# A change to a kernel

A Trainium2 kernel in Tile. Each change is traced through the code before it is run; then its result is given, and at the end why.

## The reference

~~~python
import jax, jax.numpy as jnp
from jax import lax
import numpy as np
D_MODEL = 1024
BATCH = 1
SEQ = 512
DEPTH = 2
N_META = 16
N_A_LAYERS = DEPTH // 2
N_B_LAYERS = DEPTH - N_A_LAYERS
POOL_WINDOWS = (2, 4, 8, 16)
POOL_GROUP = D_MODEL // len(POOL_WINDOWS)
SB_HEADS = 16
SB_HEAD_DIM = D_MODEL // SB_HEADS
Q_BLOCK = 128
PEER_HEADS = 8
PEER_N_KEYS = 128
PEER_N_EXPERTS = PEER_N_KEYS * PEER_N_KEYS
PEER_TOPK = 16
PEER_QUERY_DIM = 256
PEER_HALF = PEER_QUERY_DIM // 2
PEER_CHUNK = 16
EPS = 1e-6
kernel_name = "yoco_pool_stickbreak_peer"
def rmsnorm(x, g):
    xf = x.astype(jnp.float32)
    y = xf * lax.rsqrt(jnp.mean(xf * xf, axis=-1, keepdims=True) + EPS)
    return (y * g.astype(jnp.float32)).astype(x.dtype)
def pool_mixer(h, w_pool, scale):
    L = h.shape[1]
    hf = h.astype(jnp.float32)
    pos = jnp.arange(L)
    outs = []
    for g, w in enumerate(POOL_WINDOWS):
        hg = hf[..., g * POOL_GROUP:(g + 1) * POOL_GROUP]
        c = jnp.cumsum(hg, axis=1)
        c_prev = jnp.pad(c, ((0, 0), (w, 0), (0, 0)))[:, :L]
        cnt = jnp.minimum(pos + 1, w).astype(jnp.float32)[None, :, None]
        pooled = ((c - c_prev) / cnt - hg).astype(h.dtype)
        outs.append(jnp.einsum('bsc,cd->bsd', pooled, w_pool[g]))
    return jnp.concatenate(outs, axis=-1) * scale
def stick_breaking(q, k, v):
    B, L, H, dh = q.shape
    pad = (-L) % Q_BLOCK
    Lp = L + pad
    nblk = Lp // Q_BLOCK
    pw = ((0, 0), (pad, 0), (0, 0), (0, 0))
    qb = jnp.pad(q, pw).reshape(B, nblk, Q_BLOCK, H, dh).transpose(1, 0, 3, 2, 4)
    kp = jnp.pad(k, pw).transpose(0, 2, 1, 3)
    vp = jnp.pad(v, pw).transpose(0, 2, 1, 3)
    key_pos = jnp.arange(Lp)
    key_real = key_pos >= pad
    scale = SB_HEAD_DIM ** -0.5
    def block(args):
        q_blk, i = args
        q_pos = i * Q_BLOCK + jnp.arange(Q_BLOCK)
        z = jnp.einsum('bhqd,bhkd->bhqk', q_blk, kp,
                       preferred_element_type=jnp.float32) * scale
        valid = (key_pos[None, :] < q_pos[:, None]) & key_real[None, :]
        log_keep = jnp.where(valid, jax.nn.log_sigmoid(-z), 0.0)
        after = lax.cumsum(log_keep, axis=3, reverse=True) - log_keep
        log_w = jax.nn.log_sigmoid(z) + after
        wgt = jnp.where(valid, jnp.exp(log_w), 0.0)
        return jnp.einsum('bhqk,bhkd->bqhd', wgt.astype(v.dtype), vp)
    out = lax.map(block, (qb, jnp.arange(nblk)))
    out = out.transpose(1, 0, 2, 3, 4).reshape(B, Lp, H * dh)
    return out[:, pad:]
def peer(h, w_query, sub_keys, u, v):
    B, L, D = h.shape
    nchunk = L // PEER_CHUNK
    hc = h.reshape(B, nchunk, PEER_CHUNK, D).transpose(1, 0, 2, 3)
    def chunk(hx):
        q = jnp.einsum('btd,dq->btq', hx, w_query).reshape(
            B, PEER_CHUNK, PEER_HEADS, 2, PEER_HALF)
        s = jnp.einsum('bthpc,hpnc->bthpn', q, sub_keys,
                       preferred_element_type=jnp.float32)
        top_s, top_i = lax.top_k(s, PEER_TOPK)
        cand_s = (top_s[..., 0, :, None] + top_s[..., 1, None, :]).reshape(
            B, PEER_CHUNK, PEER_HEADS, PEER_TOPK * PEER_TOPK)
        cand_i = (top_i[..., 0, :, None] * PEER_N_KEYS + top_i[..., 1, None, :]).reshape(
            B, PEER_CHUNK, PEER_HEADS, PEER_TOPK * PEER_TOPK)
        best_s, best_pos = lax.top_k(cand_s, PEER_TOPK)
        expert = jnp.take_along_axis(cand_i, best_pos, axis=-1)
        gate = jax.nn.softmax(best_s, axis=-1)
        u_sel = jnp.take(u, expert, axis=0)
        v_sel = jnp.take(v, expert, axis=0)
        act = jax.nn.gelu(jnp.einsum('btd,bthkd->bthk', hx, u_sel,
                                     preferred_element_type=jnp.float32), approximate=False)
        return jnp.einsum('bthk,bthkd->btd', (gate * act).astype(h.dtype), v_sel)
    y = lax.map(chunk, hc)
    return y.transpose(1, 0, 2, 3).reshape(B, L, D)
def setup_inputs(seed: int = 0) -> dict:
    key = jax.random.key(seed)
    ks = jax.random.split(key, 16)
    f = jnp.float32
    D = D_MODEL
    nrm = lambda k, shape, s: jax.random.normal(k, shape, f) * s
    return {
        "x": jax.random.normal(ks[0], (BATCH, SEQ, D), f),
        "meta_tokens": nrm(ks[1], (N_META, D), 1.0),
        "norm_mix": 1.0 + nrm(ks[2], (DEPTH, D), 0.02),
        "norm_ffn": 1.0 + nrm(ks[3], (DEPTH, D), 0.02),
        "pool_w": nrm(ks[4], (N_A_LAYERS, len(POOL_WINDOWS), POOL_GROUP, POOL_GROUP), POOL_GROUP ** -0.5),
        "pool_scale": 0.5 + nrm(ks[5], (N_A_LAYERS, D), 0.05),
        "kv_norm": 1.0 + nrm(ks[6], (D,), 0.02),
        "w_kv": nrm(ks[7], (D, 2 * D), D ** -0.5),
        "k_norm": 1.0 + nrm(ks[8], (SB_HEAD_DIM,), 0.02),
        "w_q": nrm(ks[9], (N_B_LAYERS, D, D), D ** -0.5),
        "q_norm": 1.0 + nrm(ks[10], (N_B_LAYERS, SB_HEAD_DIM), 0.02),
        "w_o": nrm(ks[11], (N_B_LAYERS, D, D), D ** -0.5),
        "peer_wq": nrm(ks[12], (DEPTH, D, PEER_HEADS * PEER_QUERY_DIM), D ** -0.5),
        "peer_keys": nrm(ks[13], (DEPTH, PEER_HEADS, 2, PEER_N_KEYS, PEER_HALF), PEER_HALF ** -0.5),
        "peer_u": nrm(ks[14], (DEPTH, PEER_N_EXPERTS, D), D ** -0.5),
        "peer_v": nrm(ks[15], (DEPTH, PEER_N_EXPERTS, D), 0.25),
    }
def reference(x, meta_tokens, norm_mix, norm_ffn, pool_w, pool_scale, kv_norm, w_kv, k_norm,
              w_q, q_norm, w_o, peer_wq, peer_keys, peer_u, peer_v):
    B = x.shape[0]
    meta = jnp.broadcast_to(meta_tokens[None].astype(x.dtype), (B, N_META, D_MODEL))
    h = jnp.concatenate([meta, x], axis=1)
    L = h.shape[1]
    k_sh = None
    v_sh = None
    for layer in range(DEPTH):
        hn = rmsnorm(h, norm_mix[layer])
        if layer < N_A_LAYERS:
            mix = pool_mixer(hn, pool_w[layer], pool_scale[layer])
        else:
            j = layer - N_A_LAYERS
            q = jnp.einsum('bld,de->ble', hn, w_q[j]).reshape(B, L, SB_HEADS, SB_HEAD_DIM)
            q = rmsnorm(q, q_norm[j])
            mix = jnp.einsum('ble,ed->bld', stick_breaking(q, k_sh, v_sh), w_o[j])
        h = h + mix
        h = h + peer(rmsnorm(h, norm_ffn[layer]), peer_wq[layer], peer_keys[layer],
                     peer_u[layer], peer_v[layer])
        if layer == N_A_LAYERS - 1:
            kv = jnp.einsum('bld,de->ble', rmsnorm(h, kv_norm), w_kv)
            k_sh = rmsnorm(kv[..., :D_MODEL].reshape(B, L, SB_HEADS, SB_HEAD_DIM), k_norm)
            v_sh = kv[..., D_MODEL:].reshape(B, L, SB_HEADS, SB_HEAD_DIM)
    return h[:, N_META:]
_drawn_inputs = setup_inputs
def setup_inputs(seed=0):
    import zlib
    import numpy as np
    out = dict(_drawn_inputs(seed))
    spreads = {}
    factors = {'norm_mix': 2.785, 'kv_norm': 3.449, 'k_norm': 6.424, 'q_norm': 6.15}
    for name, (base, spread) in spreads.items():
        noise = np.random.default_rng([zlib.crc32(name.encode()), seed]).standard_normal(out[name].shape)
        drawn = base * np.exp(spread * noise) if base else spread * noise
        out[name] = __import__('jax').numpy.asarray(drawn.astype(out[name].dtype))
    for name, factor in factors.items():
        out[name] = (out[name] * factor).astype(out[name].dtype)
    return out
~~~

## The kernel

This version passes the check below. Parts that the changes do not touch are left out, as marked.

~~~python
from contextlib import ExitStack
import concourse.bass as bass
import concourse.tile as tile
from concourse import mybir
from concourse._compat import with_exitstack
# ... lines 6 to 11 stand in the diff
AF = mybir.ActivationFunctionType
ALU = mybir.AluOpType
AX = mybir.AxisListType
PSUM = bass.MemoryType.PSUM
DRAM = bass.MemoryType.DRAM
P = 128
D = 1024
KC = D // P
S = 512
NT = S // P
NM = 16
H = 8
NK = 128
TK = 16
NE = NK * NK
AH = 16
DH = 64
# ... lines 29 to 34 stand in the diff
ALAG = 3
JG = 4
# ... lines 37 to 49 stand in the diff
    nc = tc.nc
    v, sc, pe, gp, sy = nc.vector, nc.scalar, nc.tensor, nc.gpsimd, nc.sync
    cp = ctx.enter_context(tc.tile_pool(name="cp", bufs=1, reuse_waits="tile"))
    dram = ctx.enter_context(tc.tile_pool(name="dram", bufs=1, reuse_waits="tile", space=DRAM))
    def const(shape, dt, name):
# ... lines 55 to 60 stand in the diff
    iota_b = const([P, TK], BF, "iota_b")
    own = const([P, AH], F32, "own")
    rr = const([P, H, NM], F32, "rr")
    gkv = const([P, KC], F32, "gkv")
    gmx = const([P, KC], F32, "gmx")
    mhalf = const([P, 8], F32, "mhalf")
    gp.memset(mhalf, -0.5)
    hx = [const([P, D], F32, f"hx{i}") for i in range(NT)]
    hm = const([P, D], F32, "hm")
    sy.dma_start(hm, meta)
    sy.dma_start(hx[0], x[0, :P, :])
    dense = [i for i in range(NT) if i not in GATHERED]
# ... lines 73 to 83 stand in the diff
    n_lo = const([P, KC, S + NM], F32R, "n_lo")
    def bcast_row(t, row):
        n = row.shape[-1]
        sy.dma_start(t, bass.AP(tensor=row.tensor, offset=row.offset, ap=[[0, P], [1, n]]))
    def rstd_of(pool, t, junk="junk"):
        junk = pool.tile([P, D], BF, name=junk)
        ss = pool.tile([P, 2], F32, name="ss")
        sc.activation(junk, t, AF.Square, accum_out=ss[:, 0:1])
        gp.tensor_scalar(ss[:, 1:2], ss[:, 0:1], 1.0 / D, EPS, ALU.mult, ALU.add)
        r = pool.tile([P, 1], F32, name="rstd")
        return r, gp.tensor_tensor(r, ss[:, 1:2], mhalf[:, :1], ALU.pow)
    def norm_split(pool, psp, i, t, gain=None, xn=None, dst=None, pt_name="pt", junk="junk"):
        hi, lo, c0, n = dst or (n_hi, n_lo, i * P, P if i < NT else NM)
# ... lines 97 to 99 left out
        if gain is None:
            v.tensor_scalar(xn, t, r, None, ALU.mult)
        else:
            v.scalar_tensor_tensor(xn, t, r, gain, ALU.mult, ALU.mult)
        for b in range(2):
            pt = psp.tile([P, 4, P], F32, name=pt_name, bufs=2)
            for k in range(4):
                kk = 4 * b + k
                pe.transpose(pt[:, k, :n], xn[:n, kk * P:(kk + 1) * P], ident[:n, :n])
            hs = hi[:, 4 * b:4 * b + 4, c0:c0 + n]
            sc.activation(hs, pt[:, :, :n], AF.Copy)
            v.tensor_sub(lo[:, 4 * b:4 * b + 4, c0:c0 + n], pt[:, :, :n], hs.bitcast(F32))
        return ready
    def mm3(ps, whi, wlo, xhi, xlo, kc):
        for k in range(kc):
            pe.matmul(ps, whi(k), xhi(k), start=k == 0, stop=False)
            pe.matmul(ps, whi(k), xlo(k), start=False, stop=False)
            last = pe.matmul(ps, wlo(k), xhi(k), start=False, stop=k == kc - 1)
        return last
    def pool_mixer(gain, normed):
        with tc.tile_pool(name="pm", bufs=1, reuse_waits="tile") as s1, \
                tc.tile_pool(name="pm2", bufs=2, reuse_waits="tile") as sp, \
                tc.tile_pool(name="pmps", bufs=2, reuse_waits="tile", space=PSUM) as psp:
            gt = s1.tile([P, KC], F32, name="gmix")
            sy.dma_start(gt, bass.AP(tensor=norm_mix.tensor, offset=norm_mix.offset, ap=[[1, P], [P, KC]]))
            iota_f = s1.tile([P, P], F32, name="iota_f")
# ... lines 126 to 132 stand in the diff
                v.tensor_scalar(pj, pi, n, None, op)
                pf = s1.tile([P, 1], F32, name=name)
                v.tensor_copy(pf, pj)
                if name == "head":
                    for g in range(2):
                        v.tensor_scalar(own[:, 8 * g:8 * g + 8], iota_f[:, :8], pf, None, ALU.is_equal)
                else:
                    v.tensor_scalar(rr, iota_f[:, :NM].unsqueeze(1).to_broadcast([P, H, NM]), pf, None,
                                    ALU.is_equal)
            pw = s1.tile([P, 4, 2, 256], F32, name="pw")
            sy.dma_start(pw, pool_w[0].rearrange("g (c p) d -> p g c d", p=P))
            scale = s1.tile([P, D], F32, name="pscale")
            bcast_row(scale, pool_scale[0])
            for i in range(1, NT):
                sy.dma_start(hx[i], x[0, i * P:(i + 1) * P, :])
            bcast_row(gain, norm_ffn[0])
            for t, src in ((gkv, kv_norm), (gmx, norm_mix[1])):
                sy.dma_start(t, bass.AP(tensor=src.tensor, offset=src.offset, ap=[[1, P], [P, KC]]))
            def band(name, n, cols, shift):
                b = s1.tile([P, 4, cols], F32, name=name)
                for gi in range(4):
                    w = 2 << gi
                    gp.memset(b[:n, gi], 1.0 / w)
                    gp.affine_select(out=b[:n, gi], in_=b[:n, gi], pattern=[[-1, cols]], compare_op=ALU.is_ge,
                                     fill=0.0, base=w - 1 - shift, channel_multiplier=1)
                return b
            def causal(b, n, cols):
                gp.affine_select(out=b[:n], in_=b[:n], pattern=[[0, 4], [1, cols]], compare_op=ALU.is_ge,
                                 fill=0.0, base=0, channel_multiplier=-1)
                v.tensor_sub(b[:n], b[:n], ident[:n, :cols].unsqueeze(1).to_broadcast([n, 4, cols]))
            first = s1.tile([P, 4, NM], F32, name="first")
# ... lines 164 to 182 left out
            def pre(i):
                t = hm if i == NT else hx[i]
                r, _ = rstd_of(sp, t)
                xms[i] = sp.tile([P, D], F32, name="xm", bufs=NT + 1)
                v.tensor_scalar(xms[i], t, r, None, ALU.mult)
            def mixed(i, t, before_i):
# ... lines 189 to 191 left out
                for b in range(2):
                    pt = psp.tile([P, 4, P], F32, name="pp")
                    for k in range(4):
                        kk = 4 * b + k
                        ks = slice(kk * P, (kk + 1) * P)
                        now = main if i < NT else first
                        pe.matmul(pt[:, k, :n], xn[:n, ks], now[:n, kk // 2, :], start=True, stop=prev is None,
                                  skip_group_check=True)
                        if prev is not None:
                            m = NM if i == 0 else P
                            before = tail_m if i == 0 else tail
                            pe.matmul(pt[:, k, :NM], prev[:m, ks], before[:m, kk // 2, :], start=False, stop=True,
                                      skip_group_check=True)
                    if i < NT:
                        sc.activation(pooled[:, 4 * b:4 * b + 4], pt, AF.Copy)
                    else:
                        sc.activation(pooled[:, 4 * b:4 * b + 4].rearrange("p k (h t) -> p k h t", t=NM),
                                      pt[:, :, :NM].unsqueeze(2).to_broadcast([P, 4, H, NM]), AF.Copy)
                for half in range(2):
                    ps = psp.tile([P, 512], F32, name="pmix")
                    for gg in range(2):
                        gi = 2 * half + gg
                        for c in range(2):
                            pe.matmul(ps[:, gg * 256:(gg + 1) * 256], pooled[:, 2 * gi + c, :], pw[:, gi, c, :],
                                      start=c == 0, stop=c == 1)
                    cs = slice(half * 512, (half + 1) * 512)
                    v.tensor_add(t[:, cs], t[:, cs], ps)
            def normalized(i):
# ... lines 220 to 234 stand in the diff
            for i in range(2, NT):
                mixed(i, hx[i], i - 1)
                normalized(i - 1)
    def peer(layer, with_meta, gain, hn_nat, kp, up, finish):
        gathered = list(GATHERED)
        gout = gouts[layer]
        aout = [dram.tile([P, ND], F32, name=f"aout{layer}_{j}") for j in range(NK)]
        SM = S + NM if with_meta else S
        hi, lo = n_hi, n_lo
        with ExitStack() as cl:
            psu = cl.enter_context(tc.tile_pool(name="psu", bufs=2, reuse_waits="tile", space=PSUM))
            gr = cl.enter_context(tc.tile_pool(name="gr", bufs=1, reuse_waits="tile"))
            vmark, amark, pmark, todo = [], [], [], []
            def load_w(src):
                w = up.tile([P, KC, P], F32, name="w32", bufs=W32)
                sy.dma_start(w, src)
                whi = up.tile([P, KC, P], F32R, name="w_hi", bufs=2)
                wlo = up.tile([P, KC, P], F32R, name="w_lo", bufs=2)
                amark.append(sc.activation(whi, w, AF.Copy))
                vmark.append(v.tensor_sub(wlo, w, whi.bitcast(F32)))
                return w, whi, wlo
            ahead = {}
            def drained(g):
                while True:
                    try:
                        next(g)
                    except StopIteration as e:
                        return e.value
            def weight(key, following=None):
                for kk in (key, following):
                    if kk is not None and kk not in ahead:
                        src = peer_ut if kk[0] == "u" else peer_wq
                        ahead[kk] = load_w(src[layer, kk[1]])
                return ahead.pop(key)
            def u_parts(j, spill, following=None):
                w, whi, wlo = weight(("u", j), following)
                ps = psu.tile([P, S], F32, name="psu")
                n = 0
                for k in range(KC):
                    for a, b, st, en in ((whi, hi, k == 0, False), (whi, lo, False, False),
                                         (wlo, hi, False, k == KC - 1)):
                        m = pe.matmul(ps[:, :ND], a[:, k, :], b[:, k, :ND], start=st, stop=en)
                        n += 1
                        if n == 3 * KC:
                            pmark.append(m)
                        elif n * UPARTS % (3 * KC) == 0:
                            yield
                ac = up.tile([P, ND], F32, name="ac", bufs=FRONT + 2)
                sc.activation(ac, ps[:, :ND], AF.Gelu)
                if spill:
                    sc.dma_start(aout[j], ac)
                return ac
            def u_step(j, spill, following=None):
                return drained(u_parts(j, spill, following))
            to_scatter = []
# ... lines 290 to 304 stand in the diff
                                  reason="gates")
            def scatter(count):
                for _ in range(min(count, len(to_scatter))):
                    h, n, at, gate = to_scatter.pop(0)
                    x = gp.indirect_dma_start(out=gout, out_offset=bass.IndirectOffsetOnAxis(ap=at, axis=0),
                                              in_=gate, in_offset=None, compute_op=ALU.add)
                    if issued:
                        after(x, issued[0], sync=False)
                    issued.append(x)
                    earlier = placed[n, h - 1] if h else cleared[layer]
                    for e in earlier:
                        after(x, e)
                    tc.declare_no_dep(x.ins, group=f"gates{layer}", keep=[e.ins for e in earlier],
                                      reason="one head's slots of a token are distinct experts")
                    tc.add_to_no_dep_group(f"gates{layer}", x.ins)
                    placed.setdefault((n, h), []).append(x)
            def gather_rows(i, h, i1, i2, gate, ns, acc, first):
                ef = gr.tile([P, TK], F32, name="ef", bufs=2)
                v.tensor_scalar(ef, i1, float(NK), float(layer * NE), ALU.mult, ALU.add)
                ei = gr.tile([P, TK], I32, name=f"ei{i}_{h}")
                v.tensor_add(ei, ef, i2)
                todo.extend((i, ei[:, q:q + 1], gate[:, q:q + 1], acc, first and q == 0) for q in range(ns))
            def row_steps():
                flight = []
                def fetch():
                    item = todo.pop(0)
                    row = gr.tile([P, 2 * D], F32, name="row", bufs=NROW)
                    x = gp.indirect_dma_start(out=row, out_offset=None, in_=peer_uv,
# ... lines 333 to 337 left out
                while todo or flight:
# ... lines 339 to 341 left out
                    row, i, _, gate, acc, first = flight.pop(0)
# ... lines 343 to 351 left out
                    wt = gr.tile([P, 1], F32, name="gwt", bufs=2)
# ... lines 353 to 360 left out
            def row_step():
                if not stepping:
                    if not todo:
                        return False
                    stepping.append(row_steps())
                if next(stepping[0], 0):
                    return True
                stepping.clear()
                return row_step()
            with ExitStack() as c1:
                tp = c1.enter_context(tc.tile_pool(name="tp", bufs=1, reuse_waits="tile"))
                ps1 = c1.enter_context(tc.tile_pool(name="ps1", bufs=2, reuse_waits="tile", space=PSUM))
# ... lines 373 to 382 left out
                def select(tmp, outp, tag, tvi, tii, nh):
# ... lines 384 to 403 left out
                    v.scalar_tensor_tensor(a, shifted(3), 2.0, s4, ALU.subtract, ALU.max)
                    v.scalar_tensor_tensor(a, shifted(2), 8.0, a, ALU.subtract, ALU.max)
                    v.scalar_tensor_tensor(a, shifted(1), 24.0, a, ALU.subtract, ALU.max)
                    v.tensor_scalar(u, a, 2.0, 48.0, ALU.mult, ALU.add)
                    v.tensor_scalar(w, a, 4.0, 32.0, ALU.mult, ALU.add)
                    v.tensor_tensor(u, u, w, ALU.min)
                    v.tensor_scalar(w, a, 8.0, 16.0, ALU.mult, ALU.add)
                    v.tensor_tensor(u, u, w, ALU.min)
                    v.scalar_tensor_tensor(u, a, 16.0, u, ALU.mult, ALU.min)
                    vmark.append(v.tensor_sub(b, bp, u))
                    tib = tmp.tile([P, nh, 2, TK], BF, name=f"tib{nh}")
                    v.tensor_copy(tib, tii)
                    for half, sel in ((0, a), (1, b)):
                        oh = tmp.tile([P, ns, TK], BF, name=f"oh{nh}")
                        v.tensor_tensor(oh, iota_b.unsqueeze(1).to_broadcast([P, ns, TK]),
                                        sel.unsqueeze(2).to_broadcast([P, ns, TK]), ALU.is_equal)
                        o4 = oh.rearrange("p (h s) a -> p h s a", h=nh)
                        v.tensor_tensor(o4, o4, tib[:, :, half, :].unsqueeze(2).to_broadcast([P, nh, TK, TK]),
                                        ALU.mult)
                        ir = tmp.tile([P, ns], F32, name=f"i{half}_{nh}", bufs=2)
                        v.tensor_reduce(ir, oh, AX.X, ALU.add)
                        res.append(ir)
                    b3 = bv.rearrange("p (h s) -> p h s", h=nh)
                    dd, gate = st("dd"), outp.tile([P, ns], F32, name=f"{tag}gate")
                    v.tensor_tensor(dd.rearrange("p (h s) -> p h s", h=nh), b3,
                                    b3[:, :, 0:1].to_broadcast([P, nh, TK]), ALU.subtract)
                    sc.activation(dd, dd, AF.Exp)
                    sm = tmp.tile([P, NT], F32, name="sm")[:, :nh]
                    v.tensor_reduce(sm, dd.rearrange("p (h s) -> p h s", h=nh), AX.X, ALU.add)
                    v.reciprocal(sm, sm)
                    v.tensor_tensor(gate.rearrange("p (h s) -> p h s", h=nh),
# ... lines 435 to 440 stand in the diff
                with ExitStack() as cq:
                    qp = cq.enter_context(tc.tile_pool(name="qp", bufs=1, reuse_waits="tile"))
                    keys = qp.tile([P, 2 * H, NK], F32, name="keys")
                    sy.dma_start(keys, peer_keys[layer])
                    if with_meta:
                        zq = qp.tile([P, 2 * H, H, NM], F32, name="zq")
                        psq = cq.enter_context(tc.tile_pool(name="psq", bufs=2, reuse_waits="tile", space=PSUM))
                        gp.memset(zq, 0.0)
                    plan = []
                    nu = 0
                    for _ in range(LEAD[layer]):
                        plan.append(("u", nu))
                        nu += 1
                    for h in range(H):
                        plan += [("w", 2 * h), ("w", 2 * h + 1)]
                        td += WQ_DVE
                        tu += WQ_PE[layer]
                        while tu < td and h > 0:
                            plan.append(("u", nu))
                            nu += 1
                            tu += ucost
                    plan.append(("u", nu))
                    plan.reverse()
                    while plan[-1][0] == "u":
                        u_step(plan.pop()[1], True, plan[-1])
                        j0 += 1
                    norm_split(gr, ps1, NT - 1, hx[NT - 1], gain, hn_nat[NT - 1], pt_name="ps1", junk="prod")
                    ym = kp.tile([P, D], F32, name="gain") if with_meta else None
                    for h in range(H):
                        qts = []
                        for pp in range(2):
# ... lines 472 to 475 left out
                            if with_meta:
# ... lines 477 to 483 left out
                                sc.activation(qt[:, :half], ps[:, :half], AF.Copy)
                                sc.activation(qt[:, half:], ps2[:, :S - half], AF.Copy)
                                sc.activation(zq[:, hp, h, :], ps2[:, S - half:], AF.Copy)
                            else:
                                mm3(ps, lambda k: whi[:, k, :], lambda k: wlo[:, k, :],
                                    lambda k: hi[:, k, :S], lambda k: lo[:, k, :S], KC)
                                sc.activation(qt, ps, AF.Copy)
                            qts.append(qt)
                        tv = qp.tile([P, NT, 2, TK], F32, name="tv", bufs=2)
                        ti = qp.tile([P, NT, 2, TK], U32, name="ti", bufs=2)
                        for i2 in range(0, NT, 2):
                            pss = ps1.tile([P, 2, 2, NK], F32, name="ps1")
                            for ii in range(2):
                                for pp in range(2):
                                    pe.matmul(pss[:, ii, pp, :], qts[pp][:, (i2 + ii) * P:(i2 + ii + 1) * P],
                                              keys[:, 2 * h + pp, :], start=True, stop=True)
                            s = qp.tile([P, 2, 2, NK], F32, name="s", bufs=3)
                            sc.activation(s, pss, AF.Copy)
                            for ii in range(2):
                                for pp in range(2):
                                    top16(qp, s[:, ii, pp, :], NK, tv[:, i2 + ii, pp, :], ti[:, i2 + ii, pp, :])
                        while len(plan) > 1 and plan[-1][0] == "u":
                            u_step(plan.pop()[1], True, plan[-1])
# ... lines 507 to 513 stand in the diff
                    if with_meta:
                        pss = ps1.tile([P, 2, 2, NK], F32, name="ps1")
                        for pp in range(2):
                            for h in range(H):
                                pe.matmul(pss[:, 0, pp, :], zq[:, 2 * h + pp].rearrange("p g t -> p (g t)"),
                                          keys[:, 2 * h + pp, :], start=h == 0, stop=h == H - 1)
                        s = qp.tile([P, 2, 2, NK], F32, name="s", bufs=3)
                        sc.activation(s[:, 0], pss[:, 0], AF.Copy)
                        for pp in range(2):
# ... lines 523 to 544 stand in the diff
                order += [("u", j) for j in late[:FRONT]]
                for q in range(max(len(late) + 1 - FRONT, len(early), len(late))):
                    if q + FRONT < len(late):
                        order.append(("u", late[q + FRONT]))
                    if q < len(early):
                        order.append(("v", early[q]))
                    if q < len(late):
                        order.append(("v", late[q]))
                vs = [j for k, j in order if k == "v"]
                kept = {}
                def v_step(j):
                    r0 = layer * NE + j * NK
                    v32 = vp.tile([P, D], F32, name="v32", bufs=V32)
                    sy.dma_start(v32, peer_uv[r0:r0 + NK, D:])
                    if j in kept:
                        ac = kept.pop(j)
                    else:
                        ac = vp.tile([P, ND], F32, name="ac2", bufs=3)
# ... lines 563 to 571 stand in the diff
                    vlo = vp.tile([P, D], F32R, name="v_lo")
# ... lines 573 to 579 stand in the diff
                    vmark.append(v.tensor_sub(wlo, wt, whi.bitcast(F32)))
                    def weighted(n):
                        ts = slice(n * P, (n + 1) * P)
                        for wp, vq, st, en in ((whi, vhi, j == vs[0], False), (whi, vlo, False, False),
                                               (wlo, vhi, False, j == vs[-1])):
                            for half in range(2):
                                pe.matmul(y[n][half], wp[:, ts], vq[:, half * 512:(half + 1) * 512],
                                          start=st, stop=en)
                    return weighted
                def added(n):
                    i = dense[n]
                    for half in range(2):
                        cs = slice(half * 512, (half + 1) * 512)
                        v.tensor_add(hx[i][:, cs], hx[i][:, cs], y[n][half])
                        finish(i, cs)
                last = []
                for kind, j in order:
                    if kind == "u":
                        kept[j] = u_step(j, False)
                    else:
                        weighted = v_step(j)
                        if j in vs[-2:]:
                            last.append(weighted)
                        else:
                            for n in range(nd):
                                weighted(n)
                    tu += ucost
                    while tr < tu and row_step():
                        tr += ROW_PERIOD[layer] / 8
                while row_step():
                    pass
# ... lines 611 to 618 left out
            if with_meta:
                rps = cl.enter_context(tc.tile_pool(name="rps", bufs=1, reuse_waits="tile", space=PSUM))
# ... lines 621 to 627 left out
    def attention():
        with ExitStack() as ca:
            kvp = ca.enter_context(tc.tile_pool(name="kvp", bufs=1, reuse_waits="tile", side="right"))
# ... lines 631 to 636 left out
            with tc.tile_pool(name="kvc", bufs=1, reuse_waits="tile") as s1, \
                    tc.tile_pool(name="kvw", bufs=2, reuse_waits="tile") as sp, \
                    tc.tile_pool(name="kvps", bufs=4, reuse_waits="tile", space=PSUM) as psp:
# ... lines 640 to 685 left out
                def place(i, c, kn, which):
                    pt = psp.tile([P, 4, P], F32, name="pt", bufs=2)
                    with tc.issue_after(marks[-1].ins):
                        for q in range(2):
                            pe.transpose(pt[:, q, :], kn[:, q * P:(q + 1) * P], ident)
                    prs = slice(2 * c, 2 * c + 2)
                    cols = slice(i * P, (i + 1) * P)
                    if which == "q":
                        sc.activation(qt[:, prs, cols], pt[:, :2], AF.Copy, scale=gq)
                    elif i == NT:
                        sc.activation(kzm[:, prs, :], pt[:, :2], AF.Copy, scale=gk)
                    else:
                        v.tensor_scalar(kz[DH:, prs, 1, cols], pt[DH:, :2], gk[DH:], None, ALU.mult)
                        sc.activation(kz[:DH, prs, 0, cols], pt[:DH, :2], AF.Copy, scale=gk[:DH])
                waiting = []
                for c in range(D // CW):
                    for which, src, g, n in (("k", w_kv, gkv, NT + 1), ("q", w_q[0], gmx, NT)):
                        w = chunks.pop((which, c), None) or load_chunk(src, c, g)
                        for i in order + [NT] * (n > NT):
                            waiting.append((i, c, head_normed(i, c, project(i, w), which), which))
                            if len(waiting) > KLAG:
                                place(*waiting.pop(0))
                for c in range(D // CW):
                    w = load_chunk(w_kv, D // CW + c, gkv)
                    cs = slice(c * CW, (c + 1) * CW)
                    for i in range(NT + 1):
                        ps = project(i, w)
                        if waiting:
                            place(*waiting.pop(0))
# ... lines 715 to 722 left out
            with tc.tile_pool(name="at", bufs=3, reuse_waits="tile") as sp, tc.tile_pool(name="atc", bufs=1) as s1, \
                    tc.tile_pool(name="atps", bufs=5, reuse_waits="tile", space=PSUM) as psz, \
                    tc.tile_pool(name="atpo", bufs=2, reuse_waits="tile", space=PSUM) as pso, \
                    tc.tile_pool(name="atpm", bufs=1, reuse_waits="tile", space=PSUM) as psm:
                ntri = s1.tile([P, P], F32, name="ntri")
                gp.memset(ntri, -1.0)
                gp.affine_select(out=ntri, in_=ntri, pattern=[[-1, P]], compare_op=ALU.is_ge, fill=0.0,
                                 base=0, channel_multiplier=1)
# ... lines 731 to 736 left out
                gp.affine_select(out=negm, in_=negm, pattern=[[1, P]], compare_op=ALU.is_ge, fill=-1.0e30,
                                 base=-1, channel_multiplier=-1)
# ... lines 739 to 824 left out
                with tc.issue_after(tables.ins):
                    units = [(pr, kb, a) for pr in range(KC) for kb in range(NT - 1, -1, -1) for a in range(2)]
                    waiting, later = [], []
                    n = 0
                    while n < len(units) or waiting or later:
                        if n < len(units):
                            mark, *rest = scores(*units[n])
                            waiting.append((*units[n], *rest))
                        with tc.issue_after(mark.ins):
                            if len(waiting) > ALAG or (waiting and n >= len(units)):
                                u = waiting.pop(0)
# ... lines 836 to 840 left out
                            while later and later[0][0] <= n:
                                _, f, pr = later.pop(0)
                                f(pr)
                        n += 1
    def attention_out(gain, normed):
        with tc.tile_pool(name="wo", bufs=2, reuse_waits="tile", side="right") as sp, \
                tc.tile_pool(name="wops", bufs=4, reuse_waits="tile", space=PSUM) as psp:
# ... lines 848 to 876 left out
    with tc.tile_pool(name="k0", bufs=1, reuse_waits="tile") as k0, \
            tc.tile_pool(name="up", bufs=1, reuse_waits="tile") as up:
# ... lines 879 to 883 left out
    with tc.tile_pool(name="k1", bufs=1, reuse_waits="tile") as k1, \
            tc.tile_pool(name="up", bufs=1, reuse_waits="tile") as up:
# ... lines 886 to 890 left out
def kernel(x, meta_tokens, norm_mix, norm_ffn, pool_w, pool_scale, kv_norm, w_kv, k_norm,
# ... lines 892 to 895 left out
    ins = dict(
# ... lines 897 to 907 left out
    for name, a in ins.items():
        a = np.ascontiguousarray(a)
        arrays[f"in_{name}_dram"] = a
        args.append(nc.dram_tensor(f"in_{name}_dram", a.shape, mybir.dt.from_np(a.dtype),
# ... lines 912 to 917 left out
~~~

## The check

Each version is built for the chip and then run in the instruction-level simulator with its race detector on. The run must end, and the outputs must be finite and agree with the reference within bounds. A version can fail by a data race, a semaphore race, a deadlock, NaN or inf, wrong values, a read of memory that it has not written, or a refusal by the build. The simulator fills memory that was never written with NaN and refuses most reads of bytes that still belong to an earlier tile. Tile gives a tile its slot at its first write; tiles of one tag take their slots in the order in which the code first writes them, while other ready work may be reordered; a deadlock over slots is found when the kernel is built.

## Change 1, to the kernel above

~~~diff
--- before.py
+++ after.py
@@ -6,6 +6,7 @@
 from concourse.masks import make_identity
 F32 = mybir.dt.float32
 F32R = mybir.dt.float32r
+F16 = mybir.dt.float16
 BF = mybir.dt.bfloat16
 I32 = mybir.dt.int32
 U32 = mybir.dt.uint32
@@ -29,6 +30,11 @@
 EPS = 1e-6
 LOWEST = -3.0e38
 NCAND = 80
+GSCALE = 32768.0
+TB = 32
+BUILT = 1
+TG = 4
+GLAG = 2
 FRONT = 3
 UPARTS = 4
 KLAG = 3
@@ -37,13 +43,14 @@
 NROW = 4
 W32 = 3
 V32 = 3
-ROW_PERIOD = (12.0, 13.0)
-WQ_DVE = 27.5
+ROW_PERIOD = (12.0, 13.5)
+ROWS_A = 2
+WQ_DVE = 33.0
 WQ_PE = (15.5, 14.5)
 GATHERED = (3,)
 LEAD = (2, 2)
-EARLY = 122
-SCATTER_A = 27
+EARLY = 118
+SCATTER_A = 17
 @with_exitstack
 def trunk_kernel(ctx: ExitStack, tc: tile.TileContext, x, meta, norm_mix, norm_ffn, pool_w, pool_scale,
                  kv_norm, w_kv, k_norm, w_q, q_norm, w_o, peer_wq, peer_keys, peer_ut, peer_uv, out):
@@ -55,6 +62,7 @@
         return cp.tile(shape, dt, name=name)
     ident = const([P, P], F32, "ident")
     make_identity(nc, ident)
+    iota_x = const([P, P, TG], F16, "iota_x")
     tok = const([P, NT], F32, "tok")
     zero = const([P, 512], F32, "zero")
     gp.memset(zero, 0.0)
@@ -73,11 +81,14 @@
     nd = len(dense)
     assert dense == list(range(nd))
     ND = nd * P
-    gouts = [dram.tile([P * NK * ND, 1], F32, name=f"gout{layer}") for layer in range(2)]
+    NB = P // TB
+    NS = nd - BUILT
+    gbuilt = [dram.tile([P, BUILT * NB, NK, TB], F32, name=f"gbuilt{layer}") for layer in range(2)]
+    gouts = [dram.tile([P * NS * NB * NK * TB, 1], F32, name=f"gout{layer}") for layer in range(2)]
     cleared = [[], []]
     def clear_gates(layer, part, parts):
         g = gouts[layer].rearrange("(p c f) o -> p c (f o)", p=P, f=512)
-        n = NK * ND // 512 // parts
+        n = NK * NS * P // 512 // parts
         cleared[layer].append(sc.dma_start(g[:, part * n:(part + 1) * n, :],
                                            zero.unsqueeze(1).to_broadcast([P, n, 512])))
     n_hi = const([P, KC, S + NM], F32R, "n_hi")
@@ -126,7 +137,15 @@
             gp.iota(iota_f, pattern=[[1, P]], base=0, channel_multiplier=0, allow_small_or_imprecise_dtypes=True)
             pi = s1.tile([P, 1], I32, name="pi")
             gp.iota(pi, pattern=[[0, 1]], base=0, channel_multiplier=1)
-            gp.iota(tok, pattern=[[P, NT]], base=0, channel_multiplier=1, allow_small_or_imprecise_dtypes=True)
+            v.tensor_copy(iota_x, iota_f.unsqueeze(2).to_broadcast([P, P, TG]))
+            blk = s1.tile([P, 1], I32, name="blk")
+            v.tensor_scalar(blk, pi, TB.bit_length() - 1, None, ALU.logical_shift_right)
+            at0 = s1.tile([P, 2], F32, name="at0")
+            v.tensor_copy(at0[:, 0:1], blk)
+            v.tensor_copy(at0[:, 1:2], pi)
+            v.scalar_tensor_tensor(tok[:, 0:1], at0[:, 0:1], float(NK * TB - TB), at0[:, 1:2], ALU.mult, ALU.add)
+            for n in range(1, NS):
+                v.tensor_scalar(tok[:, n:n + 1], tok[:, 0:1], float(n * NB * NK * TB), None, ALU.add)
             v.tensor_copy(iota_b, iota_f[:, :TK])
             for op, n, name in ((ALU.logical_shift_right, 4, "head"), (ALU.bitwise_and, NM - 1, "slot")):
                 pj = s1.tile([P, 1], I32, name=f"{name}_i")
@@ -220,15 +239,13 @@
                 norm_split(sp, psp, i, hm if i == NT else hx[i], gain, normed.get(i))
             pre(NT)
             pre(0)
-            clear_gates(0, 0, 6)
+            clear_gates(0, 0, 4)
             fold()
             for i in range(1, NT):
                 pre(i)
-                clear_gates(0, i, 6)
+                clear_gates(0, i, 4)
             mixed(NT, hm, None)
-            clear_gates(0, 4, 6)
             mixed(0, hx[0], NT)
-            clear_gates(0, 5, 6)
             mixed(1, hx[1], 0)
             normalized(NT)
             normalized(0)
@@ -290,15 +307,16 @@
             placed = {}
             issued = []
             def gates_out(h, i1, i2, gate):
-                ef = gr.tile([P, nd, TK], F32, name="gf", bufs=2)
-                at = gr.tile([P, nd * TK], I32, name=f"at{h}")
-                ds = slice(0, nd * TK)
-                v.scalar_tensor_tensor(ef, i1[:, ds].rearrange("p (n q) -> p n q", q=TK), float(ND),
-                                       tok[:, :nd].unsqueeze(2).to_broadcast([P, nd, TK]), ALU.mult, ALU.add)
-                v.scalar_tensor_tensor(at, i2[:, ds], float(NK * ND), ef.rearrange("p n q -> p (n q)"),
+                ds = slice(BUILT * TK, nd * TK)
+                ef = gr.tile([P, NS, TK], F32, name="gf", bufs=2)
+                at = gr.tile([P, NS * TK], I32, name=f"at{h}")
+                v.scalar_tensor_tensor(ef, i1[:, ds].rearrange("p (n q) -> p n q", q=TK), float(TB),
+                                       tok[:, :NS].unsqueeze(2).to_broadcast([P, NS, TK]), ALU.mult, ALU.add)
+                v.scalar_tensor_tensor(at, i2[:, ds], float(NS * NB * NK * TB), ef.rearrange("p n q -> p (n q)"),
                                        ALU.mult, ALU.add)
-                to_scatter.extend((h, n, at[:, n * TK + q:n * TK + q + 1], gate[:, n * TK + q:n * TK + q + 1])
-                                  for n in range(nd) for q in range(TK))
+                to_scatter.extend((h, n, at[:, n * TK + q:n * TK + q + 1],
+                                   gate[:, (BUILT + n) * TK + q:(BUILT + n) * TK + q + 1])
+                                  for n in range(NS) for q in range(TK))
             def after(x, y, sync=True):
                 kind = mybir.DependencyClass.Sync if sync else mybir.DependencyClass.NoSync
                 tc.add_manual_dep(x.ins, y.ins.name, mybir.DependencyInfo(kind, mybir.DependencyReason.DATA),
@@ -435,6 +453,7 @@
                                     dd.rearrange("p (h s) -> p h s", h=nh),
                                     sm.unsqueeze(2).to_broadcast([P, nh, TK]), ALU.mult)
                     return (*res, gate)
+                picked = [gr.tile([P, BUILT, H * TK], F32, name=f"picked{q}") for q in range(3)]
                 ucost = 0.0098 * ND + 0.15
                 td = tu = 0.0
                 j0 = 0
@@ -507,7 +526,12 @@
                             j0 += 1
                         i1, i2, gate = select(qp, gr, f"h{h}", tv, ti, NT)
                         gates_out(h, i1, i2, gate)
+                        for dst, src in zip(picked, (i1, i2, gate)):
+                            v.tensor_copy(dst[:, :, h * TK:(h + 1) * TK],
+                                          src[:, :BUILT * TK].rearrange("p (n q) -> p n q", q=TK))
                         scatter(SCATTER_A)
+                        for _ in range(4 * ROWS_A):
+                            row_step()
                         for i in gathered:
                             of = slice(i * TK, (i + 1) * TK)
                             gather_rows(i, h, i1[:, of], i2[:, of], gate[:, of], TK, hx[i], False)
@@ -523,22 +547,76 @@
                             top16(qp, s[:, 0, pp, :], NK, tvm[:, 0, pp, :], tim[:, 0, pp, :])
                         i1, i2, gate = select(qp, gr, "gm", tvm, tim, 1)
                         gather_rows(NT, 0, i1, i2, gate, TK, ym, True)
+                gb = c1.enter_context(tc.tile_pool(name="gb", bufs=1, reuse_waits="tile"))
+                def build_gates(n, i1, i2, gate):
+                    pt = ps1.tile([P, 4, P], F32, name="ps1")
+                    for q, t in enumerate((i1, i2, gate)):
+                        pe.transpose(pt[:, q, :], t, ident)
+                    sl = gb.tile([P, 4, P], F16, name="sl", bufs=2)
+                    sc.activation(sl[:, :2], pt[:, :2], AF.Copy)
+                    sc.activation(sl[:, 2], pt[:, 2], AF.Copy, scale=GSCALE)
+                    gf = gb.tile([P, P], F32, name="gf")
+                    v.tensor_copy(gf, sl[:, 2])
+                    v.scalar_tensor_tensor(sl[:, 3], pt[:, 2], GSCALE, gf, ALU.mult, ALU.subtract)
+                    stages = {}
+                    def place(t0, ab):
+                        tb = t0 // TB
+                        if tb not in stages:
+                            stages[tb] = gb.tile([P, NK, TB], F32, name="stage", bufs=2)
+                        stage = stages[tb]
+                        pg = ps1.tile([P, TG, NK], F32, name="pg")
+                        with tc.issue_after(pmark[-1].ins):
+                            for q in range(TG):
+                                pe.matmul(pg[:, q, :], ab[:, 0, :, q], ab[:, 1, :, q], start=True, stop=False)
+                                pe.matmul(pg[:, q, :], ab[:, 0, :, q], ab[:, 2, :, q], start=False, stop=True)
+                        o = t0 % TB
+                        with tc.issue_after(amark[-1].ins):
+                            sc.activation(stage[:, :, o:o + TG].rearrange("p j t -> p t j"), pg, AF.Copy,
+                                          scale=1.0 / GSCALE)
+                        if o + TG == TB:
+                            sc.dma_start(gbuilt[layer][:, n * NB + tb], stage)
+                    waiting = []
+                    for t0 in range(0, P, TG):
+                        ab = gb.tile([P, 3, NK, TG], F16, name="ab", bufs=GLAG + 1)
+                        e1 = gb.tile([P, NK, TG], F16, name="e1", bufs=2)
+                        def col(q):
+                            return sl[:, q, t0:t0 + TG].unsqueeze(1).to_broadcast([P, NK, TG])
+                        v.tensor_tensor(ab[:, 0], iota_x, col(1), ALU.is_equal)
+                        v.tensor_tensor(e1, iota_x, col(0), ALU.is_equal)
+                        v.tensor_tensor(ab[:, 1], e1, col(2), ALU.mult)
+                        vmark.append(v.tensor_tensor(ab[:, 2], e1, col(3), ALU.mult))
+                        waiting.append((t0, ab))
+                        if len(waiting) > GLAG:
+                            place(*waiting.pop(0))
+                        yield
+                    for wq in waiting:
+                        place(*wq)
+                def gate_stream():
+                    for n in range(BUILT):
+                        yield from build_gates(n, *(t[:, n, :] for t in picked))
                 left = len(to_scatter)
                 first = j0
+                blocks = gate_stream()
                 tu = tr = 0.0
+                n = 0
                 while j0 < EARLY:
-                    u_step(j0, True, ("u", j0 + 1))
+                    for _ in u_parts(j0, True, ("u", j0 + 1)):
+                        n += 1
+                        if n % 3 == 0:
+                            next(blocks, None)
                     j0 += 1
                     scatter(left * (j0 - first) // (EARLY - first) - (left - len(to_scatter)))
                     tu += ucost
                     while tr < tu and row_step():
                         tr += ROW_PERIOD[layer] / 8
+                for _ in blocks:
+                    pass
                 scatter(len(to_scatter))
                 tr = tu
             with tc.tile_pool(name="vp", bufs=2, reuse_waits="tile") as vp, tc.tile_pool(name="psv", bufs=1, space=PSUM) as psv:
                 y = [[psv.tile([P, 512], F32, name=f"y{n}_{half}") for half in range(2)] for n in range(nd)]
                 gts = {}
-                gates = gout.rearrange("(p j t) o -> p j (t o)", p=P, j=NK)
+                gates = gout.rearrange("(p b j t) o -> p b j (t o)", p=P, j=NK, t=TB)
                 order = []
                 late = list(range(j0, NK))
                 early = list(range(j0))
@@ -563,9 +641,11 @@
                         sy.dma_start(ac, aout[j])
                     jg = j // JG
                     if jg not in gts:
-                        gts[jg] = vp.tile([P, JG, ND], F32, name="gt", bufs=3)
-                        x = sy.dma_start(gts[jg], gates[:, jg * JG:(jg + 1) * JG, :])
-                        for n in range(nd):
+                        gts[jg] = vp.tile([P, nd * NB, JG, TB], F32, name="gt", bufs=3)
+                        js = slice(jg * JG, (jg + 1) * JG)
+                        sy.dma_start(gts[jg][:, :BUILT * NB], gbuilt[layer][:, :, js, :])
+                        x = sy.dma_start(gts[jg][:, BUILT * NB:], gates[:, :, js, :])
+                        for n in range(NS):
                             for e in placed[n, H - 1]:
                                 after(x, e)
                     vhi = vp.tile([P, D], F32R, name="v_hi")
@@ -573,7 +653,8 @@
                     amark.append(sc.activation(vhi, v32, AF.Copy))
                     vmark.append(v.tensor_sub(vlo, v32, vhi.bitcast(F32)))
                     wt = vp.tile([P, ND], F32, name="wt")
-                    v.tensor_mul(wt, ac, gts[jg][:, j % JG, :])
+                    v.tensor_mul(wt.rearrange("p (b t) -> p b t", t=TB), ac.rearrange("p (b t) -> p b t", t=TB),
+                                 gts[jg][:, :, j % JG, :])
                     whi = vp.tile([P, ND], F32R, name="wt_hi")
                     wlo = vp.tile([P, ND], F32R, name="wt_lo")
                     sc.activation(whi, wt, AF.Copy)
~~~

### Trace

1. The hunks, in order.
   - F16 and the constants GSCALE, TB=32, BUILT=1, TG=4, GLAG=2, ROWS_A are added; EARLY becomes 118 and SCATTER_A 17.
   - `iota_x` [P,128,4] F16 joins `cp`.
   - DRAM: `gbuilt` is new, `gouts` shrinks to NS=2 token tiles, and `clear_gates` is resized.
   - `tok` is computed by VectorE instead of an iota.
   - The clears of layer 0 go from six parts to four.
   - `gates_out` indexes NS tiles in a new layout.
   - `picked` (three F32 tiles in `gr`) is filled per head; row steps are added in the head loop.
   - Pool `gb`, generator `build_gates` and PSUM tag `pg` in `ps1` are new, and the EARLY loop drives the generator.
   - `gt` becomes [P,12,4,32], filled by two DMAs; the product `wt` uses block views.

2. Clearing. A gout tensor has 128·2·4·128·32 elements, so 32768 per partition, or 64 rows of 512. With parts=4, n=16. Calls with part 0 (before `fold()`) and 1, 2, 3 (in the loop) cover rows 0–63, and `cleared[0]` gets four DMAs. The layer 1 calls are in lines left out; their part count is not visible and carries no finding.

3. Does `tok` agree with "(p b j t)"? Shift by `TB.bit_length() - 1` = 5. Token 0: blk 0, value 0. Token 37: 1·(4096−32)+37 = 4101 = 4096+5, which is block 1, t=5. Token 127: 3·4064+127 = 12319 = 3·4096+31. Column 1 adds 16384. Column 0 is written before the loop reads it, and `gates_out` reads only `tok[:, :NS]`, so the unwritten columns 2 and 3 are not touched there. The address is i2·32768 + i1·32 + tok, at most 127·32768+127·32+16384+12319 = 4194303, the last element and below 2^24, so fp32 arithmetic is exact.

4. The scatter. `ds` = 16:48 selects tiles 1 and 2; gate columns use `(BUILT + n) * TK + q`, the same token tile. Each head yields 32 items, keyed n in {0,1}. The DMA reading gout waits on `placed[n, H - 1]` for n in range(NS); each head's scatters wait on all of the previous head's, and head 0 on `cleared[layer]`. The final `scatter(len(to_scatter))` precedes the reads, so every key exists.

5. Row steps in the head loop. At h=0 `todo` is empty and `row_step` returns False. At h=1, eight calls consume rows queued by head 0 for tile 3. Could the add into `hx[3]` precede its norm? `norm_split(gr, ps1, NT - 1, ...)` stands before the head loop, and Tile tracks the tensor, so the later write follows that read. The body of the generator is partly left out; only a call site was added.

6. `picked`. For each h, columns 16h..16h+15 of all three tiles are copied; after h=7 all 128 are written. `i1`, `i2` are rotating tiles but are read within the same trip. `build_gates` starts after the loop, so no unwritten column is read.

7. Operands of `build_gates`. Three fp32 transposes write pt[:,0:3]; only those slices are read, so the unwritten fourth quarter is harmless. Indices up to 127 are exact in F16. A gate of 1 scales to 32768, inside F16's range. `sl[:,3]` holds the residual: one input is PSUM (`pt`) and the other is SBUF (`gf`), within the rule in the Trainium skill's "PSUM — Partial Sum Buffer" that VectorE takes at most one tensor from PSUM. Output tiles are SBUF, so F16 is no narrow PSUM write. Two F16 halves hold about 22 bits of the gate, enough for finite close values.

8. Orientation. After transposition the partitions are the 128 slots. lhsT `ab[:, 0]` is one-hot in col(1)=i2; the moving operand is one-hot in i1 times the gate. So pg[i2, token, i1] sums the slots, and repeats of one expert across heads add, as the scatter's add does. The stage is [i2, j, t], matching gates [p, j, t].

9. PSUM groups. `pg` is 4·128·4 = 2048 bytes, one bank. For q=0 the pair is start then stop; q=1's start clears the bits of the whole bank, but q=0 is already finished and its data remain, as that page says only bits are cleared. The groups are never interleaved, so nothing is lost.

10. Banks. `psu` takes 2, `ps1` takes 2 for tag ps1 and 2 for pg: 6. With `psq` at one tag the peak is 8. The tags at lines 472–483 are left out; with meta, a separate third tag in `ps1` would exceed 8. Nothing printed shows one, and `norm_split` is deliberately told to use "ps1". In the v phase `ps1` is closed: 6 y banks + 2.

11. SBUF. `gb`: sl 2 KiB, gf 0.5, stage 2·16=32, ab 3·3=9, e1 2: 45.5 KiB, opened after `cq` has released `qp` (keys 8, s 6, zq 8 with meta, and selection temporaries). The full total cannot be formed from the printed lines. `gt` stays 12·4·32·4 = 6144 bytes.

12. Slots and waits by hand. Trip 0: ab0; trip 1: ab1; trip 2: ab2, then place(0). Trip 3 needs ab0's slot, whose reader place(0) is already in program order. The middle trip 16 needs the slot of trip 13, placed at trip 15. Trip 31 places 29; the tail places 30 and 31. Stages: tb=2 first writes after tb=0's DMA was issued at the last placement of block 0 (t0=28). `pg` slot k waits on the copy of k−2. Is there a cycle through `issue_after(amark[-1].ins)`? That instruction loads w_hi for j+1, whose slot waits on matmuls of j−1; the placement matmuls follow `pmark[-1]`, also from j−1. All edges point backwards in the program, so no cycle. Both lists are nonempty since LEAD is 2.

13. Generator pacing. u_parts yields at n=6, 12, 18; one `next` per u step. The head plan produces about 40 steps, leaving well over 32 before EARLY=118, and `for _ in blocks` drains any remainder. The `for` over u_parts also runs the final Gelu and DMA of `aout`.

14. Reads in the v phase. `gbuilt[:, :, js, :]` [P,4,4,32] fills blocks 0–3, and the gates [P,8,4,32] fill 4–11. The four stage DMAs cover all of gbuilt, a Tile DRAM tile written and read in the tracked manner of `aout`. Block order 4n+tb equals ac's column order, so the product pairs the right tokens.

15. Weighing. No certain fault appears. The riskiest new access is the gbuilt round trip through `stage`; `if o + TG == TB: sc.dma_start(gbuilt[layer][:, n * NB + tb], stage)` closes it. Remaining risk is space or banks under unseen tags, and layer 1's unseen clears. The forecast is that it passes.

Verdict before the run: it passes the check (chance of passing: 82 in 100).

### Result

The version passed the check. It also gave the right result on a Trainium2 chip.

## Why change 1 passed

A near version produced NaN or inf:

~~~text
NonfiniteError: gout0_85 has 16384 nan elements, 12.5%
~~~

From that version to this one:

~~~diff
--- before.py
+++ after.py
@@ -240,13 +240,11 @@
             pre(NT)
             pre(0)
-            clear_gates(0, 0, 6)
+            clear_gates(0, 0, 4)
             fold()
             for i in range(1, NT):
                 pre(i)
-                clear_gates(0, i, 6)
+                clear_gates(0, i, 4)
             mixed(NT, hm, None)
-            clear_gates(0, 4, 6)
             mixed(0, hx[0], NT)
-            clear_gates(0, 5, 6)
             mixed(1, hx[1], 0)
             normalized(NT)
~~~

The easiest place to break was the clearing of the smaller `gouts`. With NS=2, `NK * NS * P // 512` is 64 rows per partition, and `// parts` drops any remainder. Four parts give n=16, so the calls `clear_gates(0, 0, 4)` and `clear_gates(0, i, 4)` for i=1 to 3 clear all 64 rows.

The near version kept six parts. Then n=10, and six calls clear rows 0–59. Rows 60–63, offsets 30720–32767 in each partition, stay NaN. In the layout "(p b j t)" a block spans 4096 elements, so this is block 7, j 64–127. A read of one group of four j takes 8·4·32=1024 elements per partition, 131072 in all. Its NaN part is one block of eight, 128·128=16384, or 12.5%, exactly the message's figures; that the message reports this read is likely, as it names only `gout0_85`. The scatter's `compute_op=ALU.add` cannot repair it, since NaN plus a gate is NaN.

The former kernel was protected by its size: 128·384/512 is 96 rows, and 96/6=16 leaves nothing over. The rule comes from the code's floor division and from the checker's NaN fill.

The trace in hindsight. Step 2 decided it: n=16 over parts 0–3 covers rows 0–63. The last step named the `gbuilt` round trip as the riskiest access, while the near version failed at the clears.

Step 4 says too much in one clause: `earlier = placed[n, h - 1] if h else cleared[layer]` makes a scatter wait on the previous head's scatters of its own token tile n, not on all of that head's; this is enough, because the other tile's tokens have other addresses. 

Step 2 left the layer 1 clears open, step 5 the row generator's body, and step 10 the PSUM tags, all on left-out lines; step 11 could form no SBUF total. The pass settles that layer 1's clears suffice for the values read, and that the banks and space fit. The chip run gave the right result.

To carry over. When a buffer cleared in equal parts changes size, recompute rows // parts times the number of calls and check that it reaches the full row count, because floor division drops the remainder without an error.
